# A change to a kernel

A Trainium2 kernel in raw Bass. Each change is traced through the code before it is run; then its result is given, and at the end why.

## The inputs

From the reference program:

~~~python
D_MODEL = 1024
BATCH = 1
SEQ = 256
DEPTH = 2
CHUNK = 64
Q_BLOCK = 128
EPS = 1e-6
NEG_INF = -1e30
GM_WIDTH = 512
GM_GROUPS = 4
GM_CH = GM_WIDTH // GM_GROUPS
GM_SPAN = 128
MLA_HEADS = 4
MLA_Q_RANK = 256
MLA_KV_RANK = 128
MLA_NOPE = 128
MLA_ROPE = 64
MLA_V = 128
ROPE_THETA = 10000.0
DIFF_HEADS = 4
DIFF_HEAD = 64
DIFF_V = 2 * DIFF_HEAD
REL_BUCKETS = 32
REL_MAX_DIST = 128
N_BRANCH = 3
BRANCH_WIDTH = 512
FFN_DENSE = 2816
N_EXPERTS = 8
TOP_K = 2
FFN_EXPERT = 3584
N_DENSE = (DEPTH + 1) // 2
N_MOE = DEPTH // 2
A_COLS = 2 * GM_WIDTH
C_Q_COLS = DIFF_HEADS * 2 * DIFF_HEAD
C_K_COLS = DIFF_HEADS * 2 * DIFF_HEAD
C_V_COLS = DIFF_HEADS * DIFF_V
IN_SIZES = (A_COLS, MLA_Q_RANK, MLA_KV_RANK, MLA_ROPE, C_Q_COLS, C_K_COLS, C_V_COLS)
IN_SPLITS = tuple(int(v) for v in np.cumsum(IN_SIZES)[:-1])
IN_WIDTH = int(sum(IN_SIZES))
kernel_name = 'hybrid_gmlp_mla_diffattn_moe_encoder'
~~~

The reference program's inputs, by name, type and shape:

~~~text
x: float32 [1, 256, 1024]
g_mix: float32 [2, 1024]
w_in: float32 [2, 1024, 3008]
gm_ln_g: float32 [2, 512]
gm_ln_b: float32 [2, 512]
gm_w_s: float32 [2, 4, 128, 128]
gm_b_s: float32 [2, 4, 128]
mla_g_cq: float32 [2, 256]
mla_g_ckv: float32 [2, 128]
mla_w_uq: float32 [2, 256, 768]
mla_w_ukv: float32 [2, 128, 1024]
diff_lq1: float32 [2, 64]
diff_lk1: float32 [2, 64]
diff_lq2: float32 [2, 64]
diff_lk2: float32 [2, 64]
diff_g_sub: float32 [2, 128]
rel_bias: float32 [32, 4]
w_gate: float32 [2, 3, 1024, 1024]
b_gate: float32 [2, 3, 1024]
w_branch: float32 [2, 3, 512, 1024]
w_o: float32 [2, 1024, 1024]
g_ffn: float32 [2, 1024]
ffn_w1: float32 [1, 1024, 2816]
ffn_w3: float32 [1, 1024, 2816]
ffn_w2: float32 [1, 2816, 1024]
moe_router: float32 [1, 1024, 8]
moe_w1: float32 [1, 8, 1024, 3584]
moe_w3: float32 [1, 8, 1024, 3584]
moe_w2: float32 [1, 8, 3584, 1024]
g_final: float32 [1024]
~~~

## The kernel

This version passes the check below. Parts that the changes do not touch are left out, as marked.

~~~python
import math
from contextlib import ExitStack
import concourse.bass as bass
from concourse import mybir
F32 = mybir.dt.float32
F32R = mybir.dt.float32r
I32 = mybir.dt.int32
ALU = mybir.AluOpType
ACT = mybir.ActivationFunctionType
AX = mybir.AxisListType
P = 128
TOKENS, D, DEPTH = 256, 1024, 2
NB = TOKENS // P
KD = D // P
# ... lines 15 to 17 left out
HEADS = 4
GM = 512
QR, KVR, NOPE, ROPE, VD = 256, 128, 128, 64, 128
HD = 64
QC = NOPE + ROPE
CW = QR + KVR + ROPE
FD, FE, NE = 2816, 3584, 8
# ... lines 25 to 28 left out
COLS = 32
TILES = P // COLS
SLOT = P
NM = NE + 1
EXTRA = 4
SLOTS = NE + EXTRA
PLAN = "LWLWLW"
LIGHT, CAP = PLAN.count("L"), 64
RANKED = NE - 1
# ... lines 38 to 43 left out
def wides_before(s):
    return PLAN[:s].count("W") if isinstance(s, int) else s - LIGHT
# ... lines 46 to 48 left out
PAIR = 1024
def pair_width(p):
    return min(PAIR, FE - PAIR * p)
def pair_units(p):
    return pair_width(p) // 256
ORDER = [(p, m, q) for p, m in ((0, 0), (0, 1), (1, 0), (1, 1), (0, 2), (2, 0), (2, 1), (1, 2), (3, 0), (3, 1), (2, 2), (3, 2))
# ... lines 55 to 60 stand in the diff
TAKEN = [14, 14, 23, 23, 35, 35, 40]
SPREAD = [31, 33]
SPREAD_ADDED = [33, 35]
# ... lines 64 to 68 left out
RING, EHI, EHI_WORK = 14, 4, 3
HI_OF = [n % 4 if n < 36 else (n - 36) % 3 for n in range(UNITS)]
# ... lines 71 to 78 left out
R_FFN = R_MIX + DEPTH * KD
# ... lines 80 to 83 left out
ROWS = R_BS + DEPTH * 4
G_ROUTE = R_FFN + KD
# ... lines 86 to 88 left out
T_LOW = T_IOTA + SLOT + 1
# ... lines 90 to 97 left out
MIX_UNITS = 34
G_DQ, G_DK, G_C, G_DV, G_V, G_U = range(6)
G_GATES = [6, 7, 8, 9, 10, 13]
G_BRS = [11, 12, 14, 15, 16, 17]
# ... lines 102 to 104 left out
RAW, HI = 4, 3
FSTEPS = -(-FD // 512)
FFN_UNITS = 6 * FSTEPS
LAYER0_UNITS = MIX_UNITS + FFN_UNITS
def group_units(g):
    if g >= G_O:
        return [MIX_UNITS - 4 + g - G_O, MIX_UNITS - 2 + g - G_O]
    first = sum(1 if i in G_BRS else 2 for i in range(g))
    return [first] if g in G_BRS else [first, first + 1]
def last_unit(g):
    return group_units(g)[-1]
# ... lines 116 to 125 left out
USES = (
# ... lines 127 to 129 left out
def nth_use(key):
    at = [k for k, _ in USES].index(key)
    bank = USES[at][1]
    return bank, sum(b == bank for _, b in USES[:at + 1])
def lambda_init(layer):
    return 0.8 - 0.6 * math.exp(-0.3 * layer)
def encoder(nc, ins, out):
    ctx = ExitStack()
    with ctx:
        arena_bytes = 211456
        base = -(-nc.sbuf_base // 512) * 512 + 1024
        ctx.enter_context(nc.sbuf_tensor("arena", [P, arena_bytes // 4], F32))
        def at(name, offset, shape, dtype=F32):
            size = 4
            for n in shape[1:]:
                size *= n
            assert offset + size <= arena_bytes, name
            return nc.alloc_sbuf_tensor_at(name, shape, dtype, offset=base + offset)
# ... lines 148 to 155 left out
        X = keep("X", [P, NB, D])
        over_xn = place[0]
        xn = keep("xn", [P, NB, D])
        over_h = place[0]
# ... lines 160 to 166 left out
        pcol = keep("pcol", [P, ROWS])
# ... lines 168 to 176 left out
        nrs = keep("nrs", [P, 5, NB])
# ... lines 178 to 183 left out
        def w(name, offset, shape, dtype=F32):
            return at(name, work + offset, shape, dtype)
# ... lines 186 to 244 left out
        fsil = w("fsil", o, [P, 4, TOKENS])
        fh = w("fh", o + 4096, [P, 4, TOKENS])
        fhi = [w(f"fhi{i}", o + 8192 + 8192 * i, [P, 4, TOKENS], F32R) for i in range(2)]
# ... lines 248 to 272 stand in the diff
        o += 12288
        yhi = at("yhi", over_h + 8192, [SLOT, D], F32R)
        ysb = at("ysb", over_h + 8192, [SLOT, 512])
        hid = at("hid", over_h + 12288, [SLOT, PAIR])
        eahi = at("eahi", over_mask, [P, 8, SLOT], F32R)
        ea32 = at("ea32", over_mask, [P, 8, CAP])
        Gm = at("Gm", over_mask + 4096, [P, NB, SLOT])
        Gg = at("Gg", over_mask + 5120, [P, NB, SLOT])
        GT = at("GT", over_mask + 6144, [SLOT, NB, P], F32R)
        GT32 = at("GT32", over_mask + 6144, [SLOT, NB, P])
        xs = xn[:, 0, :]
        place[0] = work + o
        lgT = at("lgT", over_h + 8192, [P, TOKENS])
        lg = keep("lg", [P, NB, NE])
        rank = keep("rank", [P, NB, NE])
        sel = keep("sel", [P, NB, NE])
        ex = keep("ex", [P, NB, NE])
        lmax = keep("lmax", [P, NB])
# ... lines 291 to 313 left out
        ones = keep("ones", [P, P])
# ... lines 315 to 317 left out
        he32 = keep("he32", [P, KD, CAP])
        big = [ctx.enter_context(nc.psum_tensor(f"big{i}", [P, 2, 512], F32)) for i in range(2)]
        small = ctx.enter_context(nc.psum_tensor("small", [P, 4, 512], F32))
        def sem(name):
            return ctx.enter_context(nc.semaphore(name))
# ... lines 323 to 335 left out
        raw_in = [sem(f"raw_in{i}") for i in range(RAW)]
# ... lines 337 to 340 left out
        unit_done = sem("unit_done")
        filled = [sem(f"filled{i}") for i in range(4)]
        freed = [sem(f"freed{i}") for i in range(4)]
# ... lines 344 to 385 left out
        br_read = [sem(f"br_read{i}") for i in range(2)]
        merged_ready = sem("merged_ready")
# ... lines 388 to 392 left out
        fhi_ready = sem("fhi_ready")
        flo_ready = sem("flo_ready")
        router_in = sem("router_in")
# ... lines 396 to 412 stand in the diff
        eunit_done = sem("eunit_done")
        picked_ready = sem("picked_ready")
        xn_ready = [sem(f"xn_ready{b}") for b in range(NB)]
# ... lines 416 to 419 left out
        xs_in = sem("xs_in")
        light_turned = sem("light_turned")
# ... lines 422 to 427 stand in the diff
        ahi_ready = sem("ahi_ready")
        alo_ready = sem("alo_ready")
# ... lines 430 to 447 left out
        skew = nc.dram_tensor("skew", [P, HEADS * (2 * TOKENS - 1)], F32, kind="Internal")
# ... lines 449 to 452 left out
        def mixer_unit(l, u):
            g = next(g for g in range(MIX_GROUPS) if u in group_units(g))
            j = group_units(g).index(u)
            if g < 6:
                c0 = (DQ0, DK0, C0, DV0, V0, U0)[g]
                cols = CW if g == G_C else 512
                src = w_in[l, 512 * j:512 * j + 512, c0:c0 + cols]
            elif g in G_GATES:
                n, half = divmod(G_GATES.index(g), 2)
                src = w_gate[l, n, 512 * j:512 * j + 512, 512 * half:512 * half + 512]
            elif g in G_BRS:
                n, half = divmod(G_BRS.index(g), 2)
                src = w_branch[l, n, :, 512 * half:512 * half + 512]
            else:
                half = g - G_O
                src = w_o[l, 512 * j:512 * j + 512, 512 * half:512 * half + 512]
# ... lines 469 to 471 left out
        def ffn_unit(f, m):
            wd = ffn_width(f)
            if m < 4:
                src = ins["ffn_w1" if m < 2 else "ffn_w3"]
                src = src[0, 512 * (m % 2):512 * (m % 2) + 512, 512 * f:512 * f + wd]
            else:
                src = ins["ffn_w2"][0, 512 * f:512 * f + wd, 512 * (m - 4):512 * (m - 4) + 512]
            return src.rearrange("(k p) n -> p k n", p=P)
# ... lines 480 to 483 left out
            if f:
                units += [(ffn_unit(f - 1, m), ffn_width(f - 1) // P, 512) for m in (4, 5)]
# ... lines 486 to 491 stand in the diff
        def hidden_tiles(p):
            if p == PAIRS - 1:
# ... lines 494 to 508 left out
        def group_end(l, g):
            return l * LAYER0_UNITS + last_unit(g) + 1
        def bc(ap, axis, shape):
            return ap.unsqueeze(axis).to_broadcast(shape)
        block = ctx.enter_context(nc.Block())
        @block.sync
        def _(sp):
            for b in range(NB):
                sp.dma_start(X[:, b, :], ins["x"][0, b * P:(b + 1) * P, :]).then_inc(x_in[b], 16)
            for u in range(NU):
                src, kt, cols = units[u]
                if u == 3:
                    sp.dma_start(tab[:, P:T_W], ins["table"][:, P:T_W]).then_inc(tab_in, 16)
                if u >= RAW:
                    sp.wait_ge(unit_done, u - RAW + 1)
                if u == 0:
                    sp.dma_start(raw[0][:, 0:2, :], src[:, 0:2, :]).then_inc(first_in, 16)
# ... lines 526 to 544 stand in the diff
                e = sp.value_load(metai[0:1, bass.ds(s, 1)], min_val=0, max_val=NE - 1)
                load_expert(s, e)
            sp.wait_ge(he_ready, 2 * last + 2)
            row = ins["g_final"].rearrange("(a d) -> a d", a=1).to_broadcast([P, D])
            sp.dma_start(gfin[:, :], row).then_inc(fin_in, 16)
            for b in range(NB):
                sp.wait_ge(x_ready, 12 + 2 * b + 2)
                sp.dma_start(out[0, b * P:(b + 1) * P, 512:1024], xn[:, b, 512:1024]).then_inc(out_done, 16)
            sp.wait_ge(out_done, 16 * 2 * NB)
        @block.gpsimd
        def _(pool):
            pool.dma_start(rb[:, :], ins["rel_bias"]).then_inc(rel_in, 16)
            pool.dma_start(onehot[:, :], ins["onehot"]).then_inc(rel_in, 16)
# ... lines 558 to 569 left out
            def middle_weights(l):
# ... lines 571 to 574 left out
                pool.dma_start(wuq[:, :, :], ins["mla_w_uq"][l].rearrange("(k p) n -> p k n", p=P)).then_inc(mix_in, 16)
                pool.dma_start(wukv[:, :], ins["mla_w_ukv"][l]).then_inc(mix_in, 16)
                pool.dma_start(wsT[0:CHUNK, :, :], ins["spatial"][l, 0:CHUNK]).then_inc(mix_in, 16)
                pool.dma_start(wsT[CHUNK:P, :, CHUNK:P], ins["spatial"][l, CHUNK:P, :, CHUNK:P]).then_inc(mix_in, 16)
            pool.wait_ge(raw_in[1], 16)
            for i, name in enumerate(("diff_lq1", "diff_lk1", "diff_lq2", "diff_lk2")):
                src = ins[name].rearrange("(a l) d -> a (l d)", a=1).to_broadcast([P, DEPTH * HD])
                pool.dma_start(lqk[:, i, :], src).then_inc(lqk_in, 16)
            pool.dma_start(rt[:, :, :], ins["router"].rearrange("(k p) e -> p k e", p=P)).then_inc(router_in, 16)
# ... lines 584 to 591 left out
            for b, (c, keys) in enumerate(((0, P), (P, TOKENS))):
                src = bass.AP(skew, TOKENS - 1 - b * P, [[skew_row - 1, P], [width, HEADS], [1, keys]])
                pool.dma_start(bmask[:, :, c:c + keys], src).then_inc(bias_in, 16)
# ... lines 595 to 633 left out
        def _(act):
# ... lines 635 to 696 left out
            def mixer(l):
# ... lines 698 to 773 left out
                for j in range(2):
                    bank, n = nth_use((l, f"AV{j}"))
                    act.wait_ge(freed[bank], n)
# ... lines 777 to 799 left out
            def dense():
                norm(1, R_FFN, MIX_UNITS)
                for f in range(FSTEPS):
# ... lines 803 to 809 left out
                    act.activation(fhi[f % 2][:, 0:nt, :], fh[:, 0:nt, :], ACT.Copy).then_inc(fhi_ready, 1)
                split_to(LAYER0_UNITS)
            act.dma_start(tab[:, T_ID:T_ID + P], ins["table"][:, T_ID:T_ID + P]).then_inc(ident_in, 16)
            act.dma_start(pcol[:, :], ins["columns"]).then_inc(cols_in, 16)
            act.wait_ge(eps_ready, 1)
            mixer(0)
# ... lines 816 to 824 stand in the diff
                    act.wait_ge(eunit_done, UNITS * (s - 1) + before)
                if n == 0:
                    act.activation(ehi[0][:, 0:1024], eraw[0][:, 0:1024], ACT.Copy).then_inc(ehi_begun, 1)
                    act.activation(ehi[0][:, 1024:2048], eraw[0][:, 1024:2048], ACT.Copy).then_inc(ehi_ready, 1)
                    return
                act.activation(ehi[HI_OF[n]][:, :], eraw[n % RING][:, :], ACT.Copy).then_inc(ehi_ready, 1)
            def gathered(s, i):
                act.wait_ge(gather_done, 2 * s + i + 1)
                for k in range(4):
                    c = G_ROUTE + 4 * i + k
                    a = act.activation(hehi[:, 4 * i + k, :], gather_place(i, k), ACT.Copy, scale=pcol[:, c:c + 1])
                a.then_inc(hehi_ready, 1)
            def outputs(s):
                act.wait_ge(gcol_ready, s + 1)
                act.wait_ge(eunit_done, UNITS * s + UNITS)
                if not (isinstance(s, int) and s == 0):
                    act.wait_ge(gather_done, 2 * s + 4)
                if is_light(s):
                    act.activation(yhi[:, 0:512], small[:, 0, :], ACT.Copy, scale=gcol[:, 0:1]).then_inc(yhi_ready, 1)
                else:
                    act.activation(yhi[:, :], flat2(small[:, 0:2, :]), ACT.Copy, scale=gcol[:, 0:1]).then_inc(yhi_ready, 1)
# ... lines 846 to 851 left out
            def turned(s, t):
                act.wait_ge(hid_turned, HE * wides_before(s) + t + 1)
                hi, _ = turn_tiles(t)
                act.activation(hi.rearrange("p a n -> p (a n)"), small[:, turn_bank(t), :], ACT.Copy).then_inc(ahi_ready, 1)
            def slot(s):
                for n in range(UNITS):
# ... lines 858 to 860 left out
                    for p in range(PAIRS):
                        if n == unit_end(p, 0) + 4:
                            act.wait_ge(eunit_done, UNITS * s + unit_end(p, 0) + 1)
# ... lines 864 to 870 left out
                    if n in HE_TAKEN and not is_light(s + 1):
                        act.wait_ge(eunit_done, UNITS * s + unit_end(PAIRS - 1, 1) + 1)
# ... lines 873 to 875 left out
            def light_slot(s, i, final=False):
                for n in range(UNITS):
                    if n == 3 and i:
                        outputs(s - 1)
                    for p in range(PAIRS):
                        if n == unit_end(p, 0):
                            act.wait_ge(eunit_done, UNITS * s + n + 1)
# ... lines 883 to 886 left out
                        if n == TURNS[2 * p]:
                            act.wait_ge(light_turned, PAIRS * i + p + 1)
                            tiles = light_width(p) // P
                            src = small[:, turn_bank(2 * p), 0:2 * tiles * CAP].rearrange("p (j h t) -> p j h t", j=tiles, h=2)
                            dst = light_tiles(p)[:, 0:2 * tiles, :].rearrange("p (h j) t -> p j h t", h=2)
                            act.activation(dst, src, ACT.Copy).then_inc(light_taken, 1)
                    if n in HE_TAKEN and not final:
                        act.wait_ge(eunit_done, UNITS * s + unit_end(PAIRS - 1, 1) + 1)
# ... lines 895 to 897 left out
                    elif n == GATES_TAKEN:
                        act.wait_ge(gt_done, s + 1)
                        act.wait_ge(final_spread, 2)
                        act.activation(flat2(GT32[:, :, :]), small[:, 2, 0:NB * P], ACT.Copy).then_inc(gt_ready, 1)
# ... lines 902 to 906 left out
            def tokens_taken(b, ks, turned):
                act.wait_ge(norm_turned, 12 + turned)
                for k in ks:
                    act.activation(hT[:, k, P * b:P * b + P], turned_place(b, k), ACT.Copy,
                                   scale=pcol[:, G_ROUTE + k:G_ROUTE + k + 1]).then_inc(xt_act, 1)
# ... lines 912 to 914 left out
            tokens_taken(1, range(4), 3)
            squares(1, 0)
            tokens_taken(1, (5, 7), 4)
# ... lines 918 to 927 stand in the diff
            for s in range(LOOP):
                if is_light(s):
                    light_slot(s, lights_before(s))
# ... lines 931 to 937 left out
            act.wait_ge(eunit_done, UNITS * last + UNITS)
            act.activation(ysb[:, :], small[:, 0, :], ACT.Copy).then_inc(y_half, 1)
# ... lines 940 to 958 left out
        def _(dve):
            steps = [0]
            def own(ins):
                steps[0] += 1
                ins.then_inc(dve_step, 1)
# ... lines 964 to 973 left out
            def turned_lo(n, gain, half):
                for k in range(4 * half, 4 * half + 4):
                    if k % 2 == 0:
                        dve.wait_ge(norm_hi, KD * n + k + 2)
# ... lines 978 to 1280 left out
            def dense():
                norm(1, R_FFN, MIX_UNITS)
                scale_taken(1)
                for f in range(FSTEPS):
# ... lines 1285 to 1288 left out
                    dve.wait_ge(unit_done, b + 2)
                    dve.tensor_tensor(fsil[:, 0:nt, :], flat2(big[0][:, :, :])[:, 0:n].rearrange("p (t n) -> p t n", t=nt),
                                      bc(rsb, 1, [P, nt, TOKENS]), ALU.mult).then_inc(fz_ready, 1)
                    split_to(b + 5)
                    dve.wait_ge(unit_done, b + 4)
# ... lines 1294 to 1301 left out
                for half in range(2):
                    for b in range(NB):
                        if b == 0:
                            dve.wait_ge(first_block, 2 + half + 1)
                        else:
                            dve.wait_ge(unit_done, LAYER0_UNITS - 1 + half)
# ... lines 1308 to 1310 left out
                        part = X[:, b, 512 * half:512 * half + 512]
                        dve.scalar_tensor_tensor(part, small[:, 2 * b + half, :], nrs[:, 1, b:b + 1], part,
# ... lines 1313 to 1317 left out
            dve.memset(mmask[0:CHUNK, CHUNK:P], MASKED)
            own(dve.memset(mmask[0:CHUNK, SCORE - CHUNK:SCORE], MASKED))
            mixer(0)
# ... lines 1321 to 1329 stand in the diff
            other = bc(lg[:, :, :], 2, [P, NB, NE, NE])
            p1, p2 = (t[:, :, :].rearrange("p b (e f) -> p b e f", e=NE) for t in (pair, pair2))
            dve.tensor_tensor(p1, other, mine, ALU.is_gt)
            own(dve.tensor_tensor(p2, other, mine, ALU.is_equal))
# ... lines 1334 to 1344 stand in the diff
            def first_picked():
                for b in range(NB):
                    i = dve.tensor_scalar(Gm[:, b, 0:CAP], tab[:, T_IOTA + 1:T_IOTA + CAP + 1], pos[:, b, 0:1], nrs[:, 3, b:b + 1],
                                          ALU.is_equal, ALU.mult)
                i.then_inc(picked_ready, 1)
            def picked(s):
                if isinstance(s, int):
                    own(dve.tensor_copy(cq[:, :, :], qP[:, :, :, s]))
                else:
# ... lines 1354 to 1361 left out
                    dve.tensor_reduce(cq[:, :, :], there[:, :, :, :], AX.X, ALU.add).then_inc(cq_made, 1)
# ... lines 1363 to 1395 left out
            def own_work(s, n, light, final=False):
# ... lines 1397 to 1404 left out
                if n in SPREAD_ADDED and not (isinstance(s, int) and s == 0):
# ... lines 1406 to 1408 left out
            def gathered(s, i):
                dve.wait_ge(hehi_ready, 2 * wides_before(s) + i + 1)
                for k in range(4):
                    c = G_ROUTE + 4 * i + k
                    d = dve.scalar_tensor_tensor(helo[:, 4 * i + k, :], gather_place(i, k), pcol[:, c:c + 1],
                                                 hehi[:, 4 * i + k, :].bitcast(F32), ALU.mult, ALU.subtract)
# ... lines 1415 to 1421 stand in the diff
                for b in range(NB):
                    dve.tensor_scalar(qS[:, 1, b, 0:NE], ex[:, b, :], lrec[:, b:b + 1], None, ALU.mult)
                own(dve.tensor_scalar(qS[:, 0, :, 0:NE], pos[:, :, :], -1.0, None, ALU.add))
                dve.tensor_copy(qS[:, :, :, NE:NM], qS[:, :, :, 0:1])
                own(dve.tensor_copy(cq[:, :, :], qS[:, :, :, 0]))
            def ranked():
                others = counts[:, 1:NE]
                shape = [P, RANKED, RANKED]
                less, even = (t[:, 0, 0:RANKED * RANKED].rearrange("p (e f) -> p e f", e=RANKED) for t in (pair, pair2))
                before = tab[:, T_LOW:T_LOW + NE * NE].rearrange("p (e f) -> p e f", e=NE)[:, 1:NE, 1:NE]
# ... lines 1432 to 1488 left out
            def light_gathered(s, i, width=CAP):
                if width == CAP:
                    dve.wait_ge(gather_done, 2 * s + i + 1)
                else:
                    dve.wait_ge(hehi_ready, 2 * wides_before(s) + i + 1)
                src = big[i][:, 1, 0:4 * width].rearrange("p (k t) -> p k t", k=4)[:, :, 0:CAP]
                gain = pcol[:, G_ROUTE + 4 * i:G_ROUTE + 4 * i + 4]
                d = dve.tensor_tensor(he32[:, 4 * i:4 * i + 4, :], src, bc(gain, 2, [P, 4, CAP]), ALU.mult)
# ... lines 1497 to 1507 stand in the diff
            gate_values()
            slot_places()
# ... lines 1510 to 1514 left out
            def slot(s):
                for n in range(UNITS):
                    unit_lo(s, n)
                    own_work(s, n, False)
                    for p in range(PAIRS):
                        if n == unit_end(p, 1) + 3:
                            dve.wait_ge(eunit_done, UNITS * s + unit_end(p, 1) + 1)
# ... lines 1522 to 1536 left out
            def light_slot(s, final=False):
                for n in range(UNITS):
                    own_work(s, n, True, final)
                    for p in range(PAIRS):
                        if n == unit_end(p, 1):
                            dve.wait_ge(eunit_done, UNITS * s + n + 1)
                            dve.wait_ge(sil_done, PAIRS * s + p + 1)
                            cols = slice(0, light_width(p))
                            dve.tensor_tensor(hid[:, cols], hid[:, cols], big[1][:, 0, cols], ALU.mult).then_inc(act_done, 1)
# ... lines 1546 to 1558 left out
            for i in range(4):
# ... lines 1560 to 1562 left out
                dve.tensor_tensor(part, part, big[half][:, b, :], ALU.add).then_inc(end_added, 1)
# ... lines 1564 to 1575 left out
        def _(pe):
# ... lines 1577 to 1609 left out
            def token_pair(us, outs, ahi, alo, k0, between, late):
                for b in range(NB):
                    for half, u in enumerate(us):
# ... lines 1613 to 1615 left out
                        rows = slice(b * P, b * P + P)
# ... lines 1617 to 1664 left out
            def turn(o, src, n=P):
                return pe.transpose(o, src, ident[0:n, 0:n])
# ... lines 1667 to 1736 left out
            def logits(b, ks):
                for k in ks:
                    if k < 4 or not b:
                        pe.wait_ge((xt_act, xt_dve)[k // 4], 4 * b + k % 4 + 1)
                    else:
                        pe.wait_ge((xt_dve, xt_act)[k % 2], (4, 8)[k % 2] + k // 2 - 1)
                    rows = slice(COLS * (k % TILES), COLS * (k % TILES) + COLS)
                    i = pe.matmul(big[0][rows, 0, P * b:P * b + P], rt[:, k, :], hT[:, k, P * b:P * b + P], start=k < TILES,
                                  stop=k >= KD - TILES)
                return i
            def mixer(l):
# ... lines 1748 to 1866 left out
                pe.wait_ge(br_read[0], 3 * l + 1)
# ... lines 1868 to 1871 left out
                pe.wait_ge(br_read[0], 3 * l + 2)
                branch(l, 4)
                pe.wait_ge(br_read[1], 3 * l + 2)
                def merged_turned(half):
                    pe.wait_ge(merged_ready, 4 * l + 3 + half)
# ... lines 1877 to 1879 left out
                for j in range(2):
                    if j and l:
                        wait_out(l, "MT2", "MT3")
# ... lines 1883 to 1886 left out
                    for g in (G_O, G_O + 1):
                        if not j:
                            pe.wait_ge(br_read[g % 2], 3 * l + 3)
# ... lines 1890 to 1895 left out
            def dense():
                for f in range(FSTEPS + 1):
                    if f < FSTEPS:
                        b = ffn_base(f)
                        for m in range(2):
                            if f:
                                pe.wait_ge((fz_ready, fh_ready)[m], f)
                            first = f == 0 and m == 0
# ... lines 1904 to 1920 left out
            dense()
            mixer(1)
            pe.wait_ge(router_in, 16)
# ... lines 1924 to 1943 stand in the diff
                    pe.wait_ge(gt_ready, s + 1)
                    pe.wait_ge(y_ready, s + 1)
                    pe.wait_ge(act_done, PAIRS * (s + 1) + PAIRS - 1)
                elif final:
# ... lines 1948 to 1950 left out
                for half in range(2):
                    rows, cols = slice(0, SLOT), slice(512 * half, 512 * half + 512)
                    if is_light(s):
                        rows, cols = slice(CAP * half, CAP * half + CAP), slice(0, 512)
                    pe.matmul(big[half][:, 1, :], GT[rows, b, :], yhi[rows, cols], start=True, stop=False)
                    i = pe.matmul(big[half][:, 1, :], GT[rows, b, :], ylo[rows, cols], start=False, stop=True)
                i.then_inc(final_spread if final else spread_done, 1)
            def gates_turned(s):
                pe.wait_ge(gg_ready, s + 1)
                for b in range(NB):
                    i = turn(small[:, 2, b * P:b * P + P], Gg[:, b, :])
                i.then_inc(gt_done, 1)
# ... lines 1963 to 1973 stand in the diff
                for b in range(NB):
                    i = pe.matmul(small[:, 2, 0:1], Gm[:, b, :], tab[:, T_TOK + b:T_TOK + b + 1], start=b == 0, stop=b == NB - 1)
                i.then_inc(numbered, 1)
            def gather(s, rows):
                pe.wait_ge(xs_in, 16 * s)
                if not (isinstance(s, int) and s < 2):
                    pe.wait_ge(spread_added, 2 * s - 2)
                for j in range(2):
# ... lines 1982 to 1984 left out
                    i.then_inc(gather_done, 1)
# ... lines 1986 to 1990 left out
            def slot(s):
                for n in range(UNITS):
                    p, m, q = ORDER[n]
                    tiles = unit_view(ehi[HI_OF[n]], n).shape[1]
                    if n in (0, 2):
                        pe.wait_ge(he_ready, 2 * s + 1 + n // 2)
# ... lines 1997 to 2004 left out
                    else:
                        pe.wait_ge(ehi_ready, UNITS * wides_before(s) + n + 1)
# ... lines 2007 to 2019 left out
                    for k in range(tiles):
                        if n == 0 and k == 1:
                            pe.wait_ge(ehi_ready, UNITS * wides_before(s) + 1)
                        for half in halves:
                            high(half, k)
                    pe.wait_ge(elo_ready, UNITS * wides_before(s) + n + 1)
# ... lines 2026 to 2028 left out
                    i.then_inc(eunit_done, 1)
# ... lines 2030 to 2035 left out
                    for t in range(HE):
# ... lines 2037 to 2041 left out
                        elif t == 4:
# ... lines 2043 to 2045 left out
                        for k in range(4):
                            c = 512 * (t % 2) + k * P
                            i = turn(small[:, turn_bank(t), SLOT * k:SLOT * k + SLOT], hid[:, c:c + P], SLOT)
                        i.then_inc(hid_turned, 1)
                    between(s, n)
# ... lines 2051 to 2057 stand in the diff
                    if m == 2:
                        pe.wait_ge(light_taken, PAIRS * i + p + 1)
                        if p == 0 and q == 0:
                            if i:
# ... lines 2062 to 2069 stand in the diff
                    def products(k, stop):
                        t = tiles * q + k
                        start = t == 0 and (m < 2 or p == 0)
                        for side in range(2):
                            d = pe.matmul(out[CAP * side:CAP * side + CAP, 0:cols], x32[:, t, :],
                                          raw32[:, k, cols * side:cols * side + cols], start=start, stop=stop)
                        return d
                    for k in range(tiles):
                        d = products(k, k == tiles - 1 and (n == UNITS - 1 or (m < 2 and tiles * q + k == KD - 1)))
                    d.then_inc(eunit_done, 1)
# ... lines 2080 to 2109 left out
            for b in range(NB):
                pe.wait_ge(y_half, 1)
                for half in range(2):
                    rows = slice(CAP * half, CAP * half + CAP)
# ... lines 2114 to 2146 left out
COLUMNS = ("g_mix", "g_ffn", "mla_g_cq", "mla_g_ckv", "diff_g_sub", "gm_b_s")
# ... lines 2148 to 2151 left out
def expert_units(w1, w3, w2):
    import numpy as np
    out = np.empty((NE, UNITS, P, 2048), np.float32)
    for n, (p, m, q) in enumerate(ORDER):
        if m < 2:
            rows = D // pair_units(p)
# ... lines 2158 to 2164 left out
def kernel(**inputs):
# ... lines 2166 to 2170 left out
    rows = np.concatenate([np.reshape(inputs[name], (-1, P)) for name in COLUMNS])
# ... lines 2172 to 2183 left out
~~~

## The check

Each version is built for the chip and then run in the instruction-level simulator with its race detector on. The run must end, and the outputs must be finite and agree with the reference within bounds. A version can fail by a data race, a semaphore race, a deadlock, NaN or inf, wrong values, a read of memory that it has not written, or a refusal by the build. The simulator fills memory that was never written with NaN and refuses most reads of bytes that still belong to an earlier tile.

## Change 1, to the kernel above

~~~diff
--- before.py
+++ after.py
@@ -55,6 +55,22 @@
          for q in range(pair_units(p))]
 UNITS = len(ORDER)
 assert UNITS == 42 and pair_width(PAIRS - 1) == 512
+FIRST = [4, 5, 6, 7, "H", 8, 9, 10, 11, 12, 13, "E0", "E1", 0, 1, 2, 3, "E2", "E3",
+         4, 5, 6, 7, 8, 9, 10, 11, 12] + list(range(14))
+assert len(FIRST) == UNITS
+FIRST_EARLY, EXTRAS = 7, [n for n, k in enumerate(FIRST) if isinstance(k, str)]
+def first_before(n):
+    users = [m for m in range(n) if FIRST[m] == FIRST[n]]
+    return users[-1] + 1 if users else 0
+def early_after(n):
+    ends = [last_unit(G_BRS[1]), group_units(G_GATES[5])[0], last_unit(G_GATES[5]), last_unit(G_GATES[5]),
+            last_unit(G_BRS[2]), last_unit(G_BRS[3]), last_unit(G_BRS[4])]
+    return (DEPTH - 1) * LAYER0_UNITS + ends[n] + RAW
+def loads_before(s, n):
+    k = n % RING
+    if isinstance(s, int) and s == 0:
+        return FIRST[:n].count(FIRST[n])
+    return FIRST.count(k) + UNITS // RING * (s - 1) + n // RING
 def unit_end(p, m):
     return max(n for n, (p2, m2, _) in enumerate(ORDER) if (p2, m2) == (p, m))
 TURNS = [10, 10, 19, 19, 31, 31, 37]
@@ -248,25 +264,27 @@
         flo = [w(f"flo{i}", o + 12288 + 8192 * i, [P, 4, TOKENS], F32R) for i in range(2)]
         ehi = [w(f"ehi{i}", 8192 * i, [P, 2048], F32R) for i in range(EHI_WORK)]
         ehi.append(at("ehi3", over_h, [P, 2048], F32R))
-        E_GATES, E_MERGED = 7, 3
         o = 8192 * (RAW + HI)
-        at_unit = [o + 8192 * i for i in range(E_GATES + E_MERGED)]
-        at_unit += [8192 * (EHI_WORK + i) for i in range(RING - E_GATES - E_MERGED)]
-        assert at_unit[-1] + 8192 <= o
+        at_unit = [8192 * (EHI_WORK + i) for i in range(4)]
+        at_unit += [o + 8192 * i for i in (3, 6, 0, 7, 4, 1, 5, 2, 8, 9)]
+        assert len(at_unit) == RING and at_unit[3] + 8192 == o
         eraw = [w(f"eraw{i}", a, [P, 2048]) for i, a in enumerate(at_unit)]
         elo = [w(f"elo{i}", a, [P, 2048], F32R) for i, a in enumerate(at_unit)]
-        o += 8192 * (E_GATES + E_MERGED)
+        o += 8192 * (RING - 4)
+        extra = {f"E{i}": w(f"extra{i}", 8192 * i, [P, 2048]) for i in range(EHI_WORK)}
+        extra["E3"] = at("extra3", over_h, [P, 2048])
+        extra["H"] = w("extra4", o, [P, 2048])
         hehi = w("hehi", o, [P, KD, SLOT], F32R)
         helo = w("helo", o + 4096, [P, KD, SLOT], F32R)
         gfin = w("gfin", o, [P, D])
-        pair = w("pair", o, [P, NB, NE * NE])
-        pair2 = w("pair2", o + 512, [P, NB, NE * NE])
-        prod = w("prod", o + 1024, [P, 2, NB, RANKED * RANKED])
-        mm = w("mm", o + 2048, [P, NM, NM])
-        tmp = w("tmp", o + 2560, [P, EXTRA, NM])
-        tmp2 = w("tmp2", o + 3072, [P, 2, NB, EXTRA * NM])
-        pick = w("pick", o + 4096, [P, EXTRA, NM])
-        ranks = w("ranks", o + 4608, [P, RANKED, RANKED])
+        pair = w("pair", o + 8192, [P, NB, NE * NE])
+        pair2 = w("pair2", o + 8704, [P, NB, NE * NE])
+        prod = w("prod", o + 9216, [P, 2, NB, RANKED * RANKED])
+        mm = w("mm", o + 10240, [P, NM, NM])
+        tmp = w("tmp", o + 10752, [P, EXTRA, NM])
+        tmp2 = w("tmp2", o + 11008, [P, 2, NB, EXTRA * NM])
+        pick = w("pick", o + 11776, [P, EXTRA, NM])
+        ranks = w("ranks", o + 12032, [P, RANKED, RANKED])
         last_hi = w("last_hi", o + 8192, [P, 4, SLOT], F32R)
         last_lo = w("last_lo", o + 10240, [P, 4, SLOT], F32R)
         last32 = w("last32", o + 8192, [P, 4, CAP])
@@ -396,17 +414,13 @@
         fin_in = sem("fin_in")
         xt_act = sem("xt_act")
         xt_dve = sem("xt_dve")
-        lgt_ready = sem("lgt_ready")
-        logits_turned = sem("logits_turned")
-        logits_done = sem("logits_done")
+        route_dve = sem("route_dve")
+        route_pe = sem("route_pe")
         counts_read = sem("counts_read")
-        lmax_ready = sem("lmax_ready")
         lexp_ready = sem("lexp_ready")
-        sel_ready = sem("sel_ready")
-        pos_done = sem("pos_done")
-        counted = sem("counted")
         routed = sem("routed")
         eraw_in = [sem(f"eraw_in{i}") for i in range(RING)]
+        extra_in = {n: sem(f"extra_in{n}") for n in EXTRAS if FIRST[n] in ("H", "E3")}
         ehi_ready = sem("ehi_ready")
         ehi_begun = sem("ehi_begun")
         elo_ready = sem("elo_ready")
@@ -422,6 +436,8 @@
         light_taken = sem("light_taken")
         gg_ready = sem("gg_ready")
         gather_done = sem("gather_done")
+        first_rows = sem("first_rows")
+        first_taken = [sem(f"first_taken{j}") for j in range(2)]
         he_ready = sem("he_ready")
         sil_done = sem("sil_done")
         act_done = sem("act_done")
@@ -486,6 +502,26 @@
         assert len(units) == LAYER0_UNITS
         units += [(mixer_unit(1, u), 4, CW if u in (4, 5) else 512) for u in range(MIX_UNITS)]
         NU = len(units)
+        def unit_in(engine, s, n):
+            if isinstance(s, int) and s == 0 and n in extra_in:
+                engine.wait_ge(extra_in[n], 16)
+            elif isinstance(s, int) and s == 0 and n in EXTRAS:
+                i = int(FIRST[n][1])
+                engine.wait_ge(raw_in[i], 16 * (len(range(i, NU, RAW)) + 1))
+            else:
+                k = FIRST[n] if isinstance(s, int) and s == 0 else n % RING
+                engine.wait_ge(eraw_in[k], 16 * (loads_before(s, n) + 1))
+        def raw_unit(s, n):
+            if isinstance(s, int) and s == 0:
+                return extra[FIRST[n]] if n in EXTRAS else eraw[FIRST[n]]
+            return eraw[n % RING]
+        def load_first(engine, n):
+            src = ins["experts"][0, n, :, :]
+            if n in EXTRAS:
+                done = extra_in[n] if n in extra_in else raw_in[int(FIRST[n][1])]
+            else:
+                done = eraw_in[FIRST[n]]
+            engine.dma_start(raw_unit(0, n)[:, :], src).then_inc(done, 16)
         def unit_view(t, n):
             p, m, _ = ORDER[n]
             return t[:, :].rearrange("p (k n) -> p k n", n=pair_width(p) if m < 2 else D)
@@ -526,19 +562,36 @@
                     sp.dma_start(raw[0][:, 2:4, :], src[:, 2:4, :]).then_inc(raw_in[0], 16)
                     continue
                 sp.dma_start(raw[u % RAW][:, 0:kt, 0:cols], src).then_inc(raw_in[u % RAW], 16)
-            def load_expert(s, e, first=False):
+                for n in range(FIRST_EARLY):
+                    if early_after(n) != u:
+                        continue
+                    if n == 2:
+                        sp.wait_ge(br_read[0], 3 * (DEPTH - 1) + 1)
+                    elif n == 6:
+                        sp.wait_ge(br_read[1], 3 * (DEPTH - 1) + 2)
+                    load_first(sp, n)
+            for n in range(FIRST_EARLY, UNITS):
+                if n == 7:
+                    sp.wait_ge(unit_done, group_end(DEPTH - 1, G_BRS[5]))
+                elif n == 8:
+                    sp.wait_ge(br_read[1], 3 * DEPTH)
+                elif n == 9:
+                    sp.wait_ge(merged_ready, 4 * DEPTH)
+                    sp.wait_ge(freed[3], nth_use((DEPTH - 1, "MT3"))[1])
+                elif n == 11:
+                    sp.wait_ge(unit_done, NU - 2)
+                elif n == 13:
+                    sp.wait_ge(unit_done, NU)
+                elif n == 18:
+                    sp.wait_ge(route_pe, 1)
+                elif n > 18:
+                    sp.wait_ge(eunit_done, first_before(n))
+                load_first(sp, n)
+            def load_expert(s, e):
                 for n in range(UNITS):
-                    if not first or n >= RING:
-                        sp.wait_ge(eunit_done, UNITS * s + (n - RING + 1))
-                    elif n == 0:
-                        sp.wait_ge(merged_ready, 4 * DEPTH)
-                    elif n == E_GATES:
-                        sp.wait_ge(freed[3], nth_use((DEPTH - 1, "MT3"))[1])
-                    elif n == E_GATES + E_MERGED:
-                        sp.wait_ge(unit_done, NU)
+                    sp.wait_ge(eunit_done, UNITS * s + (n - RING + 1))
                     src = ins["experts"][bass.ds(e, 1), n, :, :].rearrange("e p n -> p (e n)")
                     sp.dma_start(eraw[n % RING][:, :], src).then_inc(eraw_in[n % RING], 16)
-            load_expert(0, 0, first=True)
             sp.wait_ge(routed, 1)
             last = sp.value_load(metai[0:1, SLOTS:SLOTS + 1], min_val=NE - 1, max_val=SLOTS - 1)
             with sp.Fori(1, last + 1) as s:
@@ -816,9 +869,11 @@
             dense()
             mixer(1)
             def unit_hi(s, n):
-                act.wait_ge(eraw_in[n % RING], 16 * (UNITS // RING * s + n // RING + 1))
+                unit_in(act, s, n)
                 before = hi_before(n)
-                if before > 0 or not isinstance(s, int):
+                if isinstance(s, int) and s == 1 and before <= 0:
+                    act.wait_ge(eunit_done, EXTRAS[-1] + 1)
+                elif before > 0 or not isinstance(s, int):
                     act.wait_ge(eunit_done, UNITS * s + before)
                 elif s > 1:
                     assert is_light(s - 1)
@@ -918,10 +973,12 @@
             squares(1, 1).then_inc(ss_ready, 1)
             act.wait_ge(var_ready, 4)
             act.activation(nsd[:, 3, :], nvar[:, 3, :], ACT.Sqrt, scale=1.0 / D, bias=eps[:, :]).then_inc(sd_ready, 1)
+            act.wait_ge(first_rows, 1)
+            act.activation(hid[:, 0:256], big[0][:, 1, 0:256], ACT.Copy).then_inc(first_taken[0], 1)
             act.wait_ge(rs_ready, 4)
             for b in range(NB):
                 act.activation(xn[:, b, :], X[:, b, :], ACT.Copy, scale=nrs[:, 3, b:b + 1]).then_inc(xn_ready[b], 1)
-            act.wait_ge(lmax_ready, 1)
+            act.wait_ge(route_dve, 3)
             for b in range(NB):
                 i = act.activation(ex[:, b, :], lg[:, b, :], ACT.Exp, bias=lmax[:, b:b + 1], scale=nrs[:, 3, b:b + 1])
             i.then_inc(lexp_ready, 1)
@@ -1321,9 +1378,9 @@
             dense()
             mixer(1)
             variance(3)
-            dve.wait_ge(logits_done, 1)
-            dve.tensor_copy(lgT[:, :], big[0][:, 0, 0:TOKENS]).then_inc(lgt_ready, 1)
-            dve.wait_ge(logits_turned, 1)
+            dve.wait_ge(route_pe, 1)
+            dve.tensor_copy(lgT[:, :], big[0][:, 0, 0:TOKENS]).then_inc(route_dve, 1)
+            dve.wait_ge(route_pe, 2)
             own(dve.tensor_copy(lg[:, :, :], small[:, 1, 0:NB * NE].rearrange("p (b e) -> p b e", b=NB)))
             low = bc(tab[:, T_LOW:T_LOW + NE * NE].rearrange("p (e f) -> p e f", e=NE), 1, [P, NB, NE, NE])
             mine = bc(lg[:, :, :], 3, [P, NB, NE, NE])
@@ -1334,11 +1391,11 @@
             own(dve.tensor_tensor(p2, p2, low, ALU.mult))
             own(dve.tensor_tensor(p1, p1, p2, ALU.add))
             own(dve.tensor_reduce(rank[:, :, :], p1, AX.X, ALU.add))
-            dve.tensor_scalar(sel[:, :, :], rank[:, :, :], 2.0, None, ALU.is_lt).then_inc(sel_ready, 1)
+            dve.tensor_scalar(sel[:, :, :], rank[:, :, :], 2.0, None, ALU.is_lt).then_inc(route_dve, 1)
             own(dve.tensor_reduce(lmax[:, :], lg[:, :, :], AX.X, ALU.max, negate=True))
             norm_scale(3)
-            dve.tensor_tensor(lmax[:, :], lmax[:, :], nrs[:, 3, :], ALU.mult).then_inc(lmax_ready, 1)
-            dve.wait_ge(pos_done, 1)
+            dve.tensor_tensor(lmax[:, :], lmax[:, :], nrs[:, 3, :], ALU.mult).then_inc(route_dve, 1)
+            dve.wait_ge(route_pe, 3)
             places = small[:, 1, 0:NB * NE].rearrange("p (b e) -> p b e", b=NB)
             own(dve.scalar_tensor_tensor(pos[:, :, :], places, 1.0, sel[:, :, :], ALU.add, ALU.mult))
             iota = tab[:, T_IOTA:T_IOTA + SLOT]
@@ -1415,7 +1472,7 @@
                 d.then_inc(he_ready, 1)
             def gate_values():
                 dve.wait_ge(lexp_ready, 1)
-                dve.wait_ge(sel_ready, 1)
+                dve.wait_ge(route_dve, 2)
                 own(dve.tensor_tensor(ex[:, :, :], ex[:, :, :], sel[:, :, :], ALU.mult))
                 own(dve.tensor_reduce(lsum[:, :], ex[:, :, :], AX.X, ALU.add))
                 own(dve.reciprocal(lrec[:, :], lsum[:, :]))
@@ -1497,11 +1554,16 @@
                 if width == CAP:
                     d.then_inc(he_ready, 1)
             first_picked()
-            dve.wait_ge(counted, 1)
+            dve.wait_ge(route_pe, 4)
             dve.tensor_copy(counts[:, NE:NM], small[:, 0, 0:1])
             dve.tensor_copy(counts[:, 0:NE], small[:, 0, 0:NE]).then_inc(counts_read, 1)
-            for j in range(2):
-                light_gathered(0, j)
+            dve.wait_ge(first_rows, 2)
+            dve.tensor_copy(hid[:, 256:512], big[1][:, 1, 0:256]).then_inc(first_taken[1], 1)
+            dve.wait_ge(gather_done, 2)
+            for side in range(2):
+                rows = small[:, 2, :].rearrange("p (k h t) -> p h k t", k=4, h=2)[:, side]
+                gain = pcol[:, G_ROUTE + 4 * side:G_ROUTE + 4 * side + 4]
+                dve.tensor_tensor(he32[:, 4 * side:4 * side + 4, :], rows, bc(gain, 2, [P, 4, CAP]), ALU.mult).then_inc(he_ready, 1)
             dve.wait_ge(counts_read, 1)
             ranked()
             extra_slots()
@@ -1924,20 +1986,20 @@
             logits(0, range(KD))
             logits(1, range(4))
             tokens_turned(1, (range(4, KD),))
-            logits(1, range(4, KD)).then_inc(logits_done, 1)
+            logits(1, range(4, KD)).then_inc(route_pe, 1)
             brief()
-            pe.wait_ge(lgt_ready, 1)
+            pe.wait_ge(route_dve, 1)
             for b in range(NB):
                 i = pe.matmul(small[:, 1, NE * b:NE * b + NE], lgT[:, b * P:b * P + P], tab[:, T_SUM:T_SUM + NE], start=True, stop=True)
-            i.then_inc(logits_turned, 1)
+            i.then_inc(route_pe, 1)
             busy(2)
-            pe.wait_ge(sel_ready, 1)
+            pe.wait_ge(route_dve, 2)
             tri = tab[:, T_TRI:T_TRI + P]
             pe.matmul(small[:, 1, 0:NE], tri, sel[:, 0, :], start=True, stop=True)
             pe.matmul(small[:, 1, NE:2 * NE], ones[:, :], sel[:, 0, :], start=True, stop=False)
-            pe.matmul(small[:, 1, NE:2 * NE], tri, sel[:, 1, :], start=False, stop=True).then_inc(pos_done, 1)
+            pe.matmul(small[:, 1, NE:2 * NE], tri, sel[:, 1, :], start=False, stop=True).then_inc(route_pe, 1)
             pe.matmul(small[:, 0, 0:NE], ones[:, :], sel[:, 0, :], start=True, stop=False)
-            pe.matmul(small[:, 0, 0:NE], ones[:, :], sel[:, 1, :], start=False, stop=True).then_inc(counted, 1)
+            pe.matmul(small[:, 0, 0:NE], ones[:, :], sel[:, 1, :], start=False, stop=True).then_inc(route_pe, 1)
             brief()
             def spread(s, b, final):
                 if b == 0:
@@ -1963,11 +2025,16 @@
             def first_gather():
                 pe.wait_ge(picked_ready, 1)
                 for j in range(2):
-                    for k in range(4):
-                        for b in range(NB):
-                            f = (4 * j + k) * P
-                            i = pe.matmul(big[j][:, 1, CAP * k:CAP * k + CAP], X[:, b, f:f + P], Gm[:, b, 0:CAP], start=b == 0,
-                                          stop=b == NB - 1)
+                    for b in range(NB):
+                        for side in range(2):
+                            f = 512 * side + 256 * j
+                            i = pe.matmul(big[j][CAP * side:CAP * side + CAP, 1, 0:256], Gm[:, b, 0:CAP],
+                                          X[:, b, f:f + 256], start=b == 0, stop=b == NB - 1)
+                    i.then_inc(first_rows, 1)
+                for j in range(2):
+                    pe.wait_ge(first_taken[j], 1)
+                    for k in (2 * j, 2 * j + 1):
+                        i = turn(small[:, 2, k * P:k * P + P], hid[:, k * P:k * P + P])
                     i.then_inc(gather_done, 1)
             def rows_numbered(s):
                 pe.wait_ge(picked_ready, s + 1)
@@ -2051,7 +2118,9 @@
             def light_slot(s, i, final=False):
                 for n in range(UNITS):
                     p, m, q = ORDER[n]
-                    if n == 0:
+                    if isinstance(s, int) and s == 0 and n in (0, 2):
+                        pe.wait_ge(he_ready, n // 2 + 1)
+                    elif n == 0:
                         pe.wait_ge(he_ready, 2 * s + 2)
                     if m < 2 and q == 0 and p:
                         pe.wait_ge((sil_done, act_done)[m], PAIRS * s + p)
@@ -2062,8 +2131,8 @@
                                 pe.wait_ge(y_ready, s)
                             else:
                                 pe.wait_ge(counts_read, 1)
-                    pe.wait_ge(eraw_in[n % RING], 16 * (UNITS // RING * s + n // RING + 1))
-                    raw32 = unit_view(eraw[n % RING], n)
+                    unit_in(pe, s, n)
+                    raw32 = unit_view(raw_unit(s, n), n)
                     tiles = raw32.shape[1]
                     cols = light_width(p) if m < 2 else 512
                     out, x32 = (big[m][:, 0, :], he32) if m < 2 else (small[:, 0, :], light_tiles(p))
~~~

### Trace

**Step 1. The diff, hunk by hunk.**
- Constants: `FIRST` (slot of each expert-0 unit), `FIRST_EARLY`, `EXTRAS`, `first_before`, `early_after`, `loads_before`.
- SBUF: `at_unit` is permuted. `extra` buffers E0..E3 and H are added. `pair`..`ranks` move up to `o+8192`.
- Semaphores: seven routing ones become `route_dve` and `route_pe`. `extra_in` (2), `first_rows` and `first_taken` (2) are added.
- Helpers: `unit_in`, `raw_unit`, `load_first`.
- SP: units 0..6 load inside the layer-1 weight loop, and 7..41 after it.
- ACT: `unit_hi` waits; a copy of `big[0]` bank 1 to `hid`; the `route_dve` wait.
- DVE: renamed waits; a copy of `big[1]` bank 1 to `hid`; `he32` now comes from `small` bank 2.
- PE: renamed waits; `first_gather` is transposed in form; `light_slot` waits and source.

**Step 2. Counts in `FIRST`.**
The pieces are 19 + 9 + 14 = 42, so the assert holds. `EXTRAS` = [4, 11, 12, 17, 18]. Slots 0..3 and 13 occur twice and slots 4..12 three times: 10 + 27 = 37, plus 5 extras = 42. For s=1, n=0, `loads_before` gives 2, so the wait is for 48. That is two loads from expert 0 plus one from expert 1. For s=1, n=18 (slot 4) it gives 3 + 0 + 1 = 4, wait 80: three first loads, then n=4 and n=18. The numbers agree.

**Step 3. Reuse inside expert 0.**
`sp.wait_ge(eunit_done, first_before(n))`: n=19 (slot 4, user 0) waits 1; n=24 (slot 9, user 6) waits 7; n=28 (slot 0, user 13) waits 14; n=32 (user 19) waits 20; n=41 (slot 13, user 10) waits 11, already passed. For s=1, `UNITS * s + (n - RING + 1)` at n=0 is 29, which is unit 28, the last user of slot 0. No slot is overwritten early.

**Step 4. Extras over `raw` and `ehi`.**
NU = 70 + 34 = 104. Units 100, 101 and 102 occupy ring slots 0, 1 and 2. E0 and E1 follow `unit_done` ≥ 102 and E2 follows ≥ 104. `raw_in[0]` has 26 weight increments, so the wait is for 16·27, and the preceding DMA on that semaphore has already been consumed. This matters because the Trainium skill's DMA page says two in-flight DMAs on one semaphore can fill each other's count. Here they are never in flight together.
Could `ehi` for slot 1 overwrite E0..E3 before PE reads them? `act.wait_ge(eunit_done, EXTRAS[-1] + 1)` waits for 19, after unit 18, the last extra. It adds no deadlock, since `eraw_in` for s=1, n=0 already needs `eunit_done` ≥ 29.

**Step 5. E3 over `hT`.**
E3 takes 8192 bytes at `over_h`, while `lgT` starts at +8192 and `hid` at +12288. The load waits for `route_pe` ≥ 1, raised by the last `logits` matmul. Matmuls complete in order, so every `hT` read is finished.

**Step 6. Early loads.**
`early_after`: n=0 gives 70+23+4 = 97, n=1 gives 98, n=2 and 3 give 99, n=4 gives 100, n=5 gives 101, n=6 gives 102. At u=97 SP has waited for `unit_done` ≥ 94, so unit 93 is done, as intended; the others follow suit.
Region 0 waits for `br_read[0]` ≥ 4. Is that only half 0 of branch 0? `br_read[g % 2]` indexes by group parity. `G_BRS[1]` = 12 is even, so count 4 is the second half. Likewise `br_read[1]` ≥ 5 is group 15 and ≥ 6 is group 17, both second halves. The PE waits around `branch(l, 4)` fit this parity.
Which mixer buffers lie in the regions and under H is in left-out lines, so that part cannot be confirmed.

**Step 7. Can SP block the weights it has yet to load?**
At u=99 SP waits for branch unit 93 to be read before loading 100. Unit 96 reuses that bank and so needs the same read, without unit 100. At u=102 it waits for the read of unit 97; the load withheld is 103, and G_O comes after all branches. No cycle is seen.

**Step 8. Moved scratch.**
`pair` 8192–8704, `pair2` to 9216, `prod` 9216+784 = 10000, `mm` 10240+324, `tmp` 10752+144, `tmp2` 11008+576 = 11584, `pick` 11776+144, `ranks` 12032+196 = 12228, below 12288. It shares bytes with `last32`. ACT writes that only after `light_turned`, which follows DVE's `act_done`, itself after `ranked()` on the same queue. H ends where `pair` begins. The arena total is unchanged.

**Step 9. Routing semaphores.**
`route_dve`: lgT 1, sel 2, lmax 3. `route_pe`: logits 1, turned 2, places 3, counts 4. Each has one in-order incrementing engine, and each wait names the right count. Seven semaphores go and seven come, so the total stays.

**Step 10. `first_gather` values.**
For each j the output is `[64*side:+64, 1, 0:256]`, with `Gm` [P,64] stationary and 256 columns of X moving. The two sides interleave starts in one bank but in different quadrants, which the PSUM page allows. Column c of half j is feature 512·side + 256j + c. `hid` columns 256j.. hold it on partition 64·side + t. Transposing block k gives `small[p, 2, 128k + 64·side + t]` = feature 512·side + 128k + p. The DVE view splits (k h t), selects `side` and gives [P, 4, 64], matching `he32[:, 4*side:4*side+4]` and `gain`. The values hold.

**Step 11. Order and deadlock there.**
ACT waits for `first_rows` ≥ 1 before scaling `xn` and before `lexp_ready`. PE needs `picked_ready`, for which DVE needs `sd_ready` (raised by ACT just before) and `route_pe` 3. `lexp_ready` is awaited only in `gate_values()`, later. DVE then waits for `route_pe` 4 and `first_rows` 2, both independent of `xn`. PE waits for each `first_taken[j]` before transposing, so later writers of bank 1 are ordered. ACT reads `big[0]` while PE writes `big[1]`: different banks. The old `light_gathered(0, j)` waits on `gather_done` are replaced by `dve.wait_ge(gather_done, 2)`, and PE still raises it twice.

**Step 12. `he_ready` in slot 0.**
Pair 0 has 2 tiles per unit. Units 0 and 1 read tiles 0..3 after count 1, and unit 2 reads 4..7 after count 2. PE's wait for 2 also precedes later writers of `small` bank 2. `hid` is rewritten by slot 0 only after `eunit_done`, past the transposes.

**Step 13. Forecast.**
Every printed count, address and wait closes. The riskiest access is the early load of expert units over mixer buffers. It is closed as far as printed by `early_after` with the `br_read` waits, but the hidden layout of regions 6, 7 and H leaves a possible race. A pass is the forecast.

Verdict before the run: it passes the check (chance of passing: 72 in 100).

### Result

The version passed the check. It also gave the right result on a Trainium2 chip.

## Why change 1 passed

A near version failed with a data race:

~~~text
PsumBankConflict: PSUM bank conflict (core 0): Activation READ(big0) and the earlier DVE READ(big0) both use PSUM bank 1, partitions 0-31, and nothing orders them: the earlier instruction is DVE instruction #469 and engine Activation is only synchronized with DVE instructions through #466.
Prior Instruction I-3558 : DVE TensorCopy wait:S[first_rows]>=1 out=[dt.float32@hid_189_set+256:[[1024, 128], [1, 256]]] in=[dt.float32@big0_set+768:[[1024, 128], [1, 256]]]  update:S[first_taken1]++1
[cut]
~~~

From that version to this one:

~~~diff
--- before.py
+++ after.py
@@ -1558,9 +1558,9 @@
             dve.tensor_copy(counts[:, NE:NM], small[:, 0, 0:1])
             dve.tensor_copy(counts[:, 0:NE], small[:, 0, 0:NE]).then_inc(counts_read, 1)
-            dve.wait_ge(first_rows, 1)
-            dve.tensor_copy(hid[:, 256:512], big[0][:, 1, 256:512]).then_inc(first_taken[1], 1)
+            dve.wait_ge(first_rows, 2)
+            dve.tensor_copy(hid[:, 256:512], big[1][:, 1, 0:256]).then_inc(first_taken[1], 1)
             dve.wait_ge(gather_done, 2)
             for side in range(2):
-                rows = big[1][:, 1, :].rearrange("p (k h t) -> p h k t", k=4, h=2)[:, side]
+                rows = small[:, 2, :].rearrange("p (k h t) -> p h k t", k=4, h=2)[:, side]
                 gain = pcol[:, G_ROUTE + 4 * side:G_ROUTE + 4 * side + 4]
                 dve.tensor_tensor(he32[:, 4 * side:4 * side + 4, :], rows, bc(gain, 2, [P, 4, CAP]), ALU.mult).then_inc(he_ready, 1)
@@ -2025,13 +2025,15 @@
             def first_gather():
                 pe.wait_ge(picked_ready, 1)
-                for b in range(NB):
-                    for side in range(2):
-                        i = pe.matmul(big[0][CAP * side:CAP * side + CAP, 1, :], Gm[:, b, 0:CAP],
-                                      X[:, b, 512 * side:512 * side + 512], start=b == 0, stop=b == NB - 1)
-                i.then_inc(first_rows, 1)
+                for j in range(2):
+                    for b in range(NB):
+                        for side in range(2):
+                            f = 512 * side + 256 * j
+                            i = pe.matmul(big[j][CAP * side:CAP * side + CAP, 1, 0:256], Gm[:, b, 0:CAP],
+                                          X[:, b, f:f + 256], start=b == 0, stop=b == NB - 1)
+                    i.then_inc(first_rows, 1)
                 for j in range(2):
                     pe.wait_ge(first_taken[j], 1)
                     for k in (2 * j, 2 * j + 1):
-                        i = turn(big[1][:, 1, k * P:k * P + P], hid[:, k * P:k * P + P])
+                        i = turn(small[:, 2, k * P:k * P + P], hid[:, k * P:k * P + P])
                     i.then_inc(gather_done, 1)
             def rows_numbered(s):
~~~

The easiest place to break was the pair of copies that empties `first_gather`'s product. ACT copies `big[0][:, 1, 0:256]` and DVE copies the other half, with nothing ordering one against the other. In the near version DVE read `big[0][:, 1, 256:512]`: different columns, same bank, same partitions. The message names the DVE copy as the earlier read and an Activation read of big0. That this read is ACT's `first_taken[0]` copy is likely, since its instruction is not printed. The Trainium skill's PSUM page states the rule: no two engines may access one bank × quadrant at once, two reads and disjoint columns included.

Here PE splits the product by `j` into `big[j][..., 1, 0:256]`, and DVE waits `first_rows` ≥ 2 and reads `big[1][:, 1, 0:256]`. The two copies therefore touch different banks and need no order.

The transposes had to move as well. The `j = 0` pair waits only for `first_taken[0]`, ACT's copy, so leaving it in `big[1]` bank 1 would let PE write there during DVE's read (not run). `turn(small[:, 2, ...])` avoids that, and DVE reads the result only after `dve.wait_ge(gather_done, 2)`.

The trace in hindsight. The forecast was right. Steps 10 and 11 decided it: values, counts and the two-bank split. Recounted, one detail is false: step 12 says that unit 2 reads tiles 4..7, but at 2 tiles per unit it reads 4 and 5, and unit 3 reads 6 and 7. The `he_ready` count of 2 covers both, so the conclusion stands. Step 11 compared ACT's read with PE's writes to `big[1]`, but never paired ACT's copy with DVE's, which is the pair the near version lost. Nor did it say why the transposes need `small` bank 2. The branch parity in step 6, the ordering of `last32` in step 8 and the mixer layout under regions 6, 7 and H rest partly on left-out lines. The pass settles for the simulator that the early loads and H meet no live mixer buffer. The correct chip result agrees with it but does not prove the ordering.

To carry over. When one PSUM result is split between ScalarE and VectorE for evacuation, check that the two reads use different banks or quadrants or are ordered. Also check that PE's next write, released by only one reader, avoids the bank the other still reads.
